# A change to a kernel

A Trainium2 kernel in Tile. Each change is traced through the code before it is run; then its result is given, and at the end why.

## The inputs

From the reference program:

~~~python
D_MODEL = 1024
BATCH = 1
SEQ = 512
DEPTH = 1
DEC_BATCH = 1
DEC_SEQ = 2048
PAST_LEN = 128
HEAD_DIM = 64
DIFF_HEADS = D_MODEL // (4 * HEAD_DIM)
DIFF_VDIM = 2 * HEAD_DIM
DIFF_WIDTH = DIFF_HEADS * DIFF_VDIM
SWA_HEADS = D_MODEL // (2 * HEAD_DIM)
SWA_KV_HEADS = SWA_HEADS // 4
SWA_GROUP = SWA_HEADS // SWA_KV_HEADS
SWA_WIDTH = SWA_HEADS * HEAD_DIM
MIX_WIDTH = DIFF_WIDTH + SWA_WIDTH
WINDOW = 128
BLOCK = 128
QBLOCK = 128
N_EXPERTS = 16
EXPERT_FF = 1024
CAPACITY_FACTOR = 2
ROPE_THETA = 10000.0
EPS = 1e-6
W_DQ = DIFF_HEADS * 2 * HEAD_DIM
W_DK = DIFF_HEADS * 2 * HEAD_DIM
W_DV = DIFF_WIDTH
W_SQ = SWA_HEADS * HEAD_DIM
W_SK = SWA_KV_HEADS * HEAD_DIM
W_SV = SWA_KV_HEADS * HEAD_DIM
IN_WIDTH = W_DQ + W_DK + W_DV + W_SQ + W_SK + W_SV
kernel_name = "hymba_diff_band_gqa_expert_choice_encoder"
_drawn_inputs = setup_inputs
def setup_inputs(seed: int = 0) -> dict:
    key = jax.random.key(seed)
    ks = jax.random.split(key, 24)
    f32 = jnp.float32
    nrm = lambda k, shape, s: jax.random.normal(k, shape, f32) * s
    gain = lambda k, shape: 1.0 + 0.05 * jax.random.normal(k, shape, f32)
    return {
        "x_prompt": nrm(ks[0], (BATCH, SEQ, D_MODEL), 1.0),
        "x_sample": nrm(ks[1], (DEC_BATCH, DEC_SEQ, D_MODEL), 1.0),
        "attn_norm": gain(ks[2], (DEPTH, D_MODEL)),
        "w_in": nrm(ks[3], (DEPTH, D_MODEL, IN_WIDTH), D_MODEL ** -0.5),
        "diff_q_norm": gain(ks[4], (DEPTH, HEAD_DIM)),
        "diff_k_norm": gain(ks[5], (DEPTH, HEAD_DIM)),
        "lambda_q1": nrm(ks[6], (DEPTH, HEAD_DIM), 0.1),
        "lambda_k1": nrm(ks[7], (DEPTH, HEAD_DIM), 0.1),
        "lambda_q2": nrm(ks[8], (DEPTH, HEAD_DIM), 0.1),
        "lambda_k2": nrm(ks[9], (DEPTH, HEAD_DIM), 0.1),
        "diff_subln": gain(ks[10], (DEPTH, DIFF_VDIM)),
        "swa_q_norm": gain(ks[11], (DEPTH, HEAD_DIM)),
        "swa_k_norm": gain(ks[12], (DEPTH, HEAD_DIM)),
        "swa_sink": nrm(ks[13], (DEPTH, SWA_HEADS), 0.5),
        "w_out": nrm(ks[14], (DEPTH, MIX_WIDTH, D_MODEL), MIX_WIDTH ** -0.5),
        "ffn_norm": gain(ks[15], (DEPTH, D_MODEL)),
        "w_router": nrm(ks[16], (DEPTH, D_MODEL, N_EXPERTS), D_MODEL ** -0.5),
        "w_gate": nrm(ks[17], (DEPTH, N_EXPERTS, D_MODEL, EXPERT_FF), D_MODEL ** -0.5),
        "w_up": nrm(ks[18], (DEPTH, N_EXPERTS, D_MODEL, EXPERT_FF), D_MODEL ** -0.5),
        "w_down": nrm(ks[19], (DEPTH, N_EXPERTS, EXPERT_FF, D_MODEL), EXPERT_FF ** -0.5),
    }
def setup_inputs(seed=0):
    import zlib
    import numpy as np
    out = dict(_drawn_inputs(seed))
    spreads = {}
    factors = {'lambda_q1': 87.24,
     'lambda_k2': 100.924,
     'swa_q_norm': 6.672,
     'swa_k_norm': 8.0,
     'swa_sink': 8.0,
     'lambda_k1': 3.313}
    for name, (base, spread) in spreads.items():
        noise = np.random.default_rng([zlib.crc32(name.encode()), seed]).standard_normal(out[name].shape)
        drawn = base * np.exp(spread * noise) if base else spread * noise
        out[name] = __import__('jax').numpy.asarray(drawn.astype(out[name].dtype))
    for name, factor in factors.items():
        out[name] = (out[name] * factor).astype(out[name].dtype)
    return out
~~~

## The kernel

This version passes the check below. Parts that the changes do not touch are left out, as marked.

~~~python
import math
from contextlib import ExitStack
import concourse.bass as bass
import concourse.tile as tile
from concourse import mybir
from concourse.masks import make_identity
F32 = mybir.dt.float32
F32R = mybir.dt.float32r
BF = mybir.dt.bfloat16
I32 = mybir.dt.int32
AF = mybir.ActivationFunctionType
OP = mybir.AluOpType
AX = mybir.AxisListType.X
PSUM = bass.MemoryType.PSUM
DRAM = bass.MemoryType.DRAM
P = 128
D = 1024
KD = D // P
HD = 64
NS, NP = 16, 4
NB = NS + NP
T = NB * P
HEADS = 4
E = 16
CS, CP = 256, 64
NTOK = CS + CP
FF = 1024
# ... lines 28 to 31 left out
class Plan:
# ... lines 33 to 37 left out
        for name, n, key in s.listed(ring):
# ... lines 39 to 45 left out
        for name, n, key in s.listed(ring):
# ... lines 47 to 60 left out
    def run(s):
        n = len(s.ops)
        after = [[] for _ in range(n)]
# ... lines 64 to 68 left out
        for i in range(n):
            if not left[i]:
                wait.setdefault(s.ops[i][0], []).append(i)
        order = []
        for _ in range(n):
# ... lines 74 to 84 left out
            for j in after[i]:
# ... lines 86 to 88 left out
                if not left[j]:
                    wait.setdefault(s.ops[j][0], []).append(j)
        for t, i in sorted(order):
            s.ops[i][2](*s.ops[i][3])
def hybrid_encoder_kernel(tc, a, out_s, out_p):
    nc = tc.nc
    ctx = ExitStack()
    def pool(stack, name, bufs=1, space=None, side=None):
        if space is DRAM:
            return stack.enter_context(tc.tile_pool(name=name, bufs=bufs, space=space))
        kw = {} if space is None else {"space": space}
        if side is not None:
            kw["side"] = side
        return stack.enter_context(tc.tile_pool(name=name, bufs=bufs, reuse_waits="tile", **kw))
    with ctx:
# ... lines 104 to 112 left out
        n2s_d = dram.tile([NS * P, D], F32, name="n2s_d")
        n2p_d = dram.tile([NP * P, D], F32, name="n2p_d")
# ... lines 115 to 117 left out
        ident = cst.tile([P, P], F32, name="ident")
        ones = cst.tile([P, P], BF, name="ones")
        tri = cst.tile([P, P], BF, name="tri")
# ... lines 121 to 124 left out
        iota_s = cst.tile([P, CS], BF, name="iota_s")
        iota_p = cst.tile([P, 2 * CP], BF, name="iota_p")
# ... lines 127 to 133 left out
        def split_w(hi, lo, raw, gain=None):
            if gain is None:
                nc.scalar.activation(hi, raw, AF.Copy)
                nc.vector.tensor_sub(lo, raw, hi.bitcast(F32))
            else:
                nc.scalar.activation(hi, raw, AF.Copy, scale=gain)
                nc.vector.scalar_tensor_tensor(lo, raw, gain, hi.bitcast(F32), op0=OP.mult, op1=OP.subtract)
        def mm3(out, xh, xl, wh, wl, start, stop):
            nc.tensor.matmul(out, xh, wh, start=start, stop=False)
            nc.tensor.matmul(out, xh, wl, start=False, stop=False)
            nc.tensor.matmul(out, xl, wh, start=False, stop=stop)
        def posblk(b):
            return b if b < NS else b - NS
        with ExitStack() as st:
# ... lines 148 to 164 left out
                return [(p or xsp).tile([P, KD, P], F32R, name=f"x{c}", bufs=1 if p else 2) for c in "hl"]
# ... lines 166 to 181 left out
                raw = wr.tile([P, 4, 512], F32, name="wraw")
# ... lines 183 to 190 left out
                    t = xtp.tile([P, NS, HD], F32, name="cs", tag="xtok")
# ... lines 192 to 244 left out
                hl = wk.tile([P, HEADS, 2, P], F32R, name="hl")
# ... lines 246 to 279 left out
            Z, R, X = {}, {}, {}
# ... lines 281 to 503 left out
                sm = SM[b, h] = smp.tile([P, 3 * P], F32, name="sm", bufs=7)
# ... lines 505 to 538 left out
                    PT[b, c] = ptp.tile([P, 2, 3, 2, P], F32R, name="pt")
# ... lines 540 to 590 left out
            def at(dt, f, *args):
                events.append((clock[0] + dt, len(events), f, args))
            def tick(dt):
                clock[0] += dt
                while True:
                    due = [e for e in events if e[2] is not None and e[0] <= clock[0]]
                    if not due:
                        return
                    e = min(due, key=lambda e: e[:2])
                    events[e[1]] = (e[0], e[1], None, None)
                    e[2](*e[3])
# ... lines 602 to 619 left out
            def band_ops(b, h):
                c, g, odd = h // 2, h // 4, h % 2
                s, m, t, pt, po, o = (b, h, "s"), (b, h, "m"), (b, h, "t"), (b, c, "pt"), (b, g, "po"), (b, g, "o")
# ... lines 623 to 677 left out
        wrw = pool(ctx, "wrE", 2, side="right")
# ... lines 679 to 682 left out
        with ExitStack() as st:
# ... lines 684 to 718 left out
            class Unit:
# ... lines 720 to 732 left out
                def q(u, j):
                    c, half = divmod(j, 2)
# ... lines 735 to 744 left out
                def exp(u, j):
                    c, half = divmod(j, 2)
                    if j == 0:
                        u.pr = {}
                        u.sm = wk.tile([P, 2, 2], F32, name="csum")
                    if half == 0:
                        u.pr[c] = pp.tile([P, NS * P], F32, name=f"p{c}", bufs=3 - c)
                    nc.scalar.activation(u.pr[c][:, half * 1024:(half + 1) * 1024], u.S.pop(j), AF.Exp,
                                         bias=u.mx[:, c, 2:], scale=SCALE, accum_out=u.sm[:, c, half:half + 1])
                def sums(u):
                    u.r = wk.tile([P, 2], F32, name="cr")
                    nc.vector.tensor_add(u.r, u.sm[:, :, 0], u.sm[:, :, 1])
                    u.ratio()
# ... lines 758 to 770 left out
                def t(u, g):
                    u.pt = ps1.tile([P, 4, P], F32, name="cpt")
# ... lines 773 to 828 left out
            class Prompt(Unit):
# ... lines 830 to 842 left out
                def exp(u):
                    u.pr = [pp.tile([P, NP * P], F32, name=f"p{c}") for c in range(2)]
# ... lines 845 to 861 left out
            def load_wo(c, h):
                raw = wo_raw[c, h] = wrw.tile([P, 2048], F32, name="wraw")
# ... lines 864 to 886 left out
                return [mxp.tile([P, KD, P], F32R, name=f"mt{c}") for c in "hl"]
# ... lines 888 to 895 left out
            def first_split(i):
                src = first["t"] if i < 2 else MX[0][1]
                hi, lo = (t[:, i // 2 * 4:i // 2 * 4 + 4] for t in MT[0])
# ... lines 899 to 908 left out
            H, N2, NT_, MT, MX, RT, first = ({} for _ in range(7))
# ... lines 910 to 916 left out
            def plan_values(h):
                pl.op(-1, "load", 5, load_values, h, w=[("v", h)], ring=("vd", 2, ("v", h)))
            stream = [(h, i) for h in range(HEADS) for i in range(NS // 4)]
            plan_queries(*stream.pop(0))
            plan_keys(0)
            plan_values(0)
            plan_queries(*stream.pop(0))
            plan_keys(1)
            late = NS * (HEADS - 1)
            for h in range(HEADS):
                for i in range(NS):
                    if h * NS + i == late + NS - 3:
                        pl.op(-1, "load", 2, first_mx, w=["mx"], r=[("st", late + j) for j in range(4)])
                        pl.op(late + NS - 4, "pe", 0.44, first_t, r=["mx"], w=["mt"], ring=("t", 1, "mt"))
                        for j, (e, d) in enumerate((("act", 0.5), ("dve", 0.6), ("act", 0.6), ("pool", 1.25))):
                            pl.op(late + NS - 4, e, d, first_split, j, r=["mx", "mt"] + [("ms", j - 1)] * (j % 2), w=[("ms", j)])
                    Unit(h * NS + i, h, i).plan(pl)
                    if i % 4 == 3 and stream:
                        plan_queries(*stream.pop(0))
# ... lines 936 to 939 left out
            for c in range(2):
                for h in range(2):
                    raw = ("wr", c, h)
                    pl.op(-1, "load", 3, load_wo, c, h, w=[raw], ring=("wr", 2, raw))
                    for k in range(0 if c else 4):
                        hi, n = ("wh", h, k), late + 4 + 4 * h + k
                        pl.op(n, "act", 0.6, split_wo_h, c, h, k, r=[raw, ("wh", 0, 0)], w=[hi], ring=None if h + k else ("kd0", 1, hi))
                        pl.op(n, "pool", 1.25, split_wo_l, c, h, k, nc.gpsimd, r=[raw, hi], w=[("wl", h, k)])
            for k in range(KD):
                pl.op(late + NS + 8, "pe", 0.64, first_out, k, r=[("wl", 1, 3), ("ms", 3 if k > 3 else 1)], w=["out"],
                      ring=None if k else ("s", 3, "out"))
            pl.op(late + NS + 8, "dve", 0.6, first_add, r=["out", "mx"])
            pl.run()
        affs = keep.tile([P, NS, E], F32, name="affs")
        affp = keep.tile([P, NP, E], F32, name="affp")
        slots = keep.tile([P, NS, E], F32, name="slots")
        slotp = keep.tile([P, NP, E], F32, name="slotp")
        auxs = keep.tile([P, NS, E, 5], BF, name="auxs")
        auxp = keep.tile([P, NP, E, 5], BF, name="auxp")
        tk = pool(ctx, "topk", side="right")
        bits = 3
        nj = (1 << bits) - 1
        steps = tk.tile([P, 30 // bits, nj], I32, name="steps")
        def choose(aff, slot, nb, C, nm):
# ... lines 964 to 971 stand in the diff
            base = wk.tile([P, nj, E], I32, name="base" + nm, bufs=1)
            nc.vector.memset(th, 0)
            cf = cand.bitcast(F32)
            def over(x):
                return x[:, None, :].to_broadcast([P, nj, E])
            for i in range(30 // bits):
                bit = 30 - bits * (i + 1)
                step = steps[:, i, :, None].to_broadcast([P, nj, E])
                if i == 0:
                    nc.vector.tensor_tensor(cand, over(th), step, op=OP.bitwise_or)
                else:
                    nc.vector.tensor_tensor(cand, over(r), base, op=OP.bitwise_or)
                nc.vector.tensor_tensor(cmp, aff[:, None].to_broadcast([P, nj, nb, E]),
                                        cf[:, :, None, :].to_broadcast([P, nj, nb, E]), op=OP.is_ge)
                if i:
                    nc.vector.tensor_tensor(th, th, r, op=OP.bitwise_or)
                if bit:
# ... lines 989 to 995 stand in the diff
                with nc.allow_low_precision(reason="sums of at most seven equal powers of two are exact"):
                    nc.vector.tensor_reduce(r, t.rearrange("p j e -> p e j"), axis=AX, op=OP.add)
            nc.vector.tensor_tensor(th, th, r, op=OP.bitwise_or)
            thb = th.bitcast(F32)[:, None, :].to_broadcast([P, nb, E])
# ... lines 1000 to 1063 stand in the diff
            wp = pool(st, "wD")
            wk = pool(st, "wkD", 2)
# ... lines 1066 to 1074 stand in the diff
                for k in range(4):
                    nc.tensor.transpose(pt[:, k, :], mx[0][:, k * P:(k + 1) * P], ident)
                split_w(hi[:, :4], lo[:, :4], pt)
                nc.scalar.activation(hi[:, 4:], mx[1], AF.Copy)
                nc.gpsimd.tensor_sub(lo[:, 4:], mx[1], hi[:, 4:].bitcast(F32))
                return hi, lo
            def slow(b):
                return NS <= b < NB - 1
            def split_n(b):
                src = N2[b]
                pt = ps.tile([P, KD, P], F32, name="dpt")
                for k in range(KD):
                    nc.tensor.transpose(pt[:, k, :], src[:, k * P:(k + 1) * P], ident)
                hi = wk.tile([P, KD, P], F32R, name="nth", bufs=1)
                lo = wk.tile([P, KD, P], F32R, name="ntl", bufs=1)
                split_w(hi, lo, pt)
                NT_[b] = hi, lo
            def where(b):
                return (out_s, n2s_d, b, affs) if b < NS else (out_p, n2p_d, b - NS, affp)
            def outproj(b, c):
                mh, ml = MT[b]
                cs = slice(c * 512, (c + 1) * 512)
                o = ps.tile([P, 512], F32, name="do", bufs=2)
                for k in range(KD):
                    mm3(o, mh[:, k, :], ml[:, k, :], wo[c][:, 0, k], wo[c][:, 1, k], k == 0, k == KD - 1)
                    tick(1)
                h = H[b]
                nc.vector.tensor_add(h[:, cs], o, h[:, cs])
            def norm2(b):
                out, n2d, r, aff = where(b)
# ... lines 1105 to 1111 stand in the diff
                if slow(b):
                    nc.scalar.activation(n2, h, AF.Copy, scale=s[:, 2:3])
# ... lines 1114 to 1139 stand in the diff
                nc.vector.tensor_scalar(sm[:, 1:2], sm[:, 0:1], -1.0, None, op0=OP.mult)
                nc.scalar.activation(lg, lg, AF.Exp, bias=sm[:, 1:2], accum_out=sm[:, 2:3])
                nc.vector.reciprocal(sm[:, 3:4], sm[:, 2:3])
                nc.vector.tensor_scalar(aff[:, r, :], lg, sm[:, 3:4], None, op0=OP.mult)
            bcast_row(ffn_g, a["ffn_norm"], D)
            nc.sync.dma_start(wrr, a["w_router"].rearrange("(k p) e -> p k e", p=P))
            for h in range(2):
                for k in range(4):
# ... lines 1148 to 1153 stand in the diff
                    try:
                        next(gens[0])
                    except StopIteration:
                        gens.pop(0)
            for h in range(2):
                load_prompt(h)
# ... lines 1160 to 1166 stand in the diff
                    load_res(b + 1)
                if b == 0:
                    for j in range(HEADS * NP):
                        at(14 + 18 * j, lambda j=j: Prompt(0, j // NP, j % NP).start())
                    for h in range(2, HEADS):
                        at(72 * h - 50, load_prompt, h)
                if b == NS + 1:
                    rest.close()
                    wsp = pool(ctx, "wsE", 3, side="right")
# ... lines 1176 to 1194 stand in the diff
                tick(1)
# ... lines 1196 to 1264 stand in the diff
            def first_turn(x, q):
                if q < 4:
                    pt = ps.tile([P, 2, 2 * P], F32, name="pt0", tag=f"gu{q % 2}")
                    ks, ts = slice(2 * q, 2 * q + 2), slice(0, 2 * P)
                else:
                    pt = ps.tile([P, KD, CP], F32, name="pt0", tag="dn")
                    ks, ts = slice(0, KD), slice(2 * P, NT)
                for i, k in enumerate(range(ks.start, ks.stop)):
                    for gi, (t0, n) in enumerate(groups):
# ... lines 1274 to 1281 stand in the diff
                pt = ps.tile([P, 512], F32, name="pt", bufs=1)
                for gi, (t0, n) in enumerate(groups):
# ... lines 1284 to 1316 stand in the diff
                        fs = slice((f % 4) * 512, (f % 4 + 1) * 512)
                        if gi < 2:
                            ts = slice(gi * P, (gi + 1) * P)
                            mm3(p, x.hh[:, f, ts], x.hl[:, f, ts], wh[:, fs], wl[:, fs], f == 0, f == KD - 1)
                        else:
# ... lines 1322 to 1386 stand in the diff
    v = {k: np.asarray(x) for k, x in inputs.items()}
    x = np.ascontiguousarray(np.concatenate([v["x_sample"][0], v["x_prompt"][0]], axis=0))
    w_in = v["w_in"][0]
    a = {"x": x}
    a["xT"] = x.reshape(NB, P, KD, P).transpose(0, 3, 2, 1)
    a["w_in"] = w_in[:, :2048].reshape(KD, P, 4, 512).transpose(2, 1, 0, 3)
    a["w_in_kv"] = w_in[:, 2048:].reshape(KD, P, 256).transpose(1, 0, 2)
    for n in ("attn_norm", "diff_q_norm", "diff_k_norm", "lambda_q1", "lambda_k1", "lambda_q2", "lambda_k2",
              "diff_subln", "swa_q_norm", "swa_k_norm", "swa_sink", "w_out", "ffn_norm", "w_router"):
        a[n] = v[n][0]
    a["attn_norm"] = a["attn_norm"].reshape(KD, P).T
    gu = np.stack([v["w_gate"][0], v["w_up"][0]], axis=0)
    a["w_gu"] = gu.reshape(2, E, KD, P, FF // P, P).transpose(1, 4, 3, 0, 2, 5).reshape(E, FF // P, P, 2048)
    a["w_dn"] = v["w_down"][0].reshape(E, 2, 4, P, 2, 512).transpose(0, 4, 1, 3, 2, 5).reshape(E, 2, 2, P, 2048)
    inv = (np.float32(1.0) / (10000.0 ** (np.arange(0, HD, 2) / HD)).astype(np.float32)).astype(np.float32)
    ang = np.arange(NS * P, dtype=np.float32)[:, None] * inv[None, :]
    ang = np.concatenate([ang, ang], axis=-1).astype(np.float64)
    sgn = np.where(np.arange(HD) < HD // 2, -1.0, 1.0)
    cs = np.stack([np.cos(ang), np.sin(ang) * sgn]).astype(np.float32)
    a["cos_sin"] = cs.reshape(2, NS, P, HD).transpose(2, 0, 1, 3)
    return {k: np.ascontiguousarray(x) for k, x in a.items()}
def kernel(**inputs):
    import numpy as np
    import concourse.bacc as bacc
    from concourse.bass_utils import run_bass_kernel_spmd
# ... lines 1412 to 1415 left out
    outs = [nc.dram_tensor(f"out_{i}_dram", s, mybir.dt.from_np(np.dtype(d)), kind="ExternalOutput").ap()
            for i, (s, d) in enumerate(_OUTS)]
# ... lines 1418 to 1422 left out
~~~

## The check

Each version is built for the chip and then run in the instruction-level simulator with its race detector on. The run must end, and the outputs must be finite and agree with the reference within bounds. A version can fail by a data race, a semaphore race, a deadlock, NaN or inf, wrong values, a read of memory that it has not written, or a refusal by the build. The simulator fills memory that was never written with NaN and refuses most reads of bytes that still belong to an earlier tile. Tile gives a tile its slot at its first write; tiles of one tag take their slots in the order in which the code first writes them, while other ready work may be reordered; a deadlock over slots is found when the kernel is built.

## Change 1, to the kernel above

~~~diff
--- before.py
+++ after.py
@@ -964,8 +964,7 @@
             wk = tk
             th = wk.tile([P, E], I32, name="th" + nm, bufs=1)
             cand = wk.tile([P, nj, E], I32, name="cand" + nm, bufs=1)
-            size = max(2 * nj, 16) * nb * E // 4
-            cmp = wk.tile([P, size], F32, name="cmp" + nm, tag="cmp" + nm, bufs=1).bitcast(BF)
+            cmp = wk.tile([P, 8 * nb * E], BF, name="cmp" + nm, bufs=1)
             cmp = cmp[:, :nj * nb * E].rearrange("p (j b e) -> p j b e", j=nj, b=nb)
             t = wk.tile([P, nj, E], F32, name="t" + nm, bufs=1)
             r = wk.tile([P, E], I32, name="r" + nm, bufs=1)
@@ -989,7 +988,7 @@
                     nc.vector.tensor_tensor(base, over(th), steps[:, i + 1, :, None].to_broadcast([P, nj, E]),
                                             op=OP.bitwise_or)
                 yield
-                cv = small_ps()[:, :nj * E].rearrange("p (j e) -> p j e", e=E)
+                cv = cnt_ps()[:, :nj * E].rearrange("p (j e) -> p j e", e=E)
                 for b in range(nb):
                     nc.tensor.matmul(cv, ones, cmp[:, :, b, :], start=(b == 0), stop=(b == nb - 1))
                 nc.vector.tensor_scalar(t, cv, float(C), float(1 << bit), op0=OP.is_ge, op1=OP.mult)
@@ -1000,64 +999,121 @@
             m = wk.tile([P, 2, nb, E], BF, name="gteq" + nm, bufs=1)
             nc.vector.tensor_tensor(m[:, 0], aff, thb, op=OP.is_gt)
             nc.vector.tensor_tensor(m[:, 1], aff, thb, op=OP.is_equal)
+            cnt = wk.tile([P, E], BF, name="cnt" + nm, bufs=1)
+            with nc.allow_low_precision(reason="sums of at most sixteen ones are exact"):
+                nc.vector.tensor_reduce(cnt, m[:, 0].rearrange("p b e -> p e b"), axis=AX, op=OP.add)
             yield
-            n = 2 * nb * E
-            run = wk.tile([P, size], F32, name="run" + nm, tag="cmp" + nm, bufs=1)
-            run = [run[:, i * n:(i + 1) * n].rearrange("p (s b e) -> p s b e", s=2, b=nb) for i in range(2)]
-            def sums(lhs):
-                x = small_ps()[:, :n].rearrange("p (s b e) -> p s b e", s=2, e=E)
-                nc.tensor.matmul(x, lhs, m, start=True, stop=True)
-                return x
-            eng = nc.gpsimd if nb == NS else nc.vector
-            nc.scalar.activation(run[0], sums(ones), AF.Copy)
-            st, cur = 1, 0
-            while st < nb:
-                x, y = run[cur], run[1 - cur]
-                eng.tensor_tensor(y[:, :, st:], x[:, :, st:], x[:, :, :nb - st], op=OP.add)
-                eng.tensor_copy(y[:, :, :st], x[:, :, :st])
-                st, cur = 2 * st, 1 - cur
-            if nb == NS:
-                for _ in range(3):
-                    yield
-            incl, s0 = run[cur], run[1 - cur]
-            pre = sums(tri)
-            nc.vector.tensor_tensor(s0[:, :, 1:], pre[:, :, 1:], incl[:, :, :nb - 1], op=OP.add)
-            nc.vector.tensor_copy(s0[:, :, 0], pre[:, :, 0])
-            nc.vector.tensor_tensor(s0[:, 1], s0[:, 1], incl[:, 0, nb - 1, None, :].to_broadcast([P, nb, E]), op=OP.add)
+            s0 = cnt_ps()[:, :2 * nb * E].rearrange("p (s b e) -> p s b e", s=2, e=E)
+            nc.tensor.matmul(s0, tri, m, start=True, stop=False)
+            for d in range(1, nb):
+                nc.tensor.matmul(s0[:, :, d:], ones, m[:, :, :nb - d], start=False, stop=False)
+            nc.tensor.matmul(s0[:, 1], ones, cnt[:, None, :].to_broadcast([P, nb, E]), start=False, stop=True)
+            sel = wk.tile([P, 2, nb, E], F32, name="sel" + nm, bufs=1)
+            for s in range(2):
+                nc.vector.scalar_tensor_tensor(sel[:, s], s0[:, s], -4096.0, m[:, s], op0=OP.add, op1=OP.mult)
+            nc.vector.scalar_tensor_tensor(slot, sel[:, 0], 4096.0, sel[:, 1], op0=OP.add, op1=OP.add)
             yield
-            for s in range(2):
-                nc.vector.scalar_tensor_tensor(s0[:, s], s0[:, s], -4096.0, m[:, s], op0=OP.add, op1=OP.mult)
-            nc.vector.scalar_tensor_tensor(slot, s0[:, 0], 4096.0, s0[:, 1], op0=OP.add, op1=OP.add)
-            yield
-        def gate_parts(aff, aux, nb, nm):
+        def places(aux, nb):
             nc.gpsimd.tensor_copy(aux[:, :, :, 0], pid_i[:, :nb, None].to_broadcast([P, nb, E]))
             nc.gpsimd.tensor_copy(aux[:, :, :, 1], bid_i[:, :nb, None].to_broadcast([P, nb, E]))
+        def gate_parts(aff, aux, nb, nm):
             r = tk.tile([P, nb, E], F32, name="gres" + nm, bufs=1)
             nc.gpsimd.tensor_copy(aux[:, :, :, 2], aff)
+            yield
             nc.gpsimd.tensor_sub(r, aff, aux[:, :, :, 2])
+            yield
             nc.gpsimd.tensor_copy(aux[:, :, :, 3], r)
+            yield
             nc.gpsimd.tensor_sub(r, r, aux[:, :, :, 3])
+            yield
             nc.gpsimd.tensor_copy(aux[:, :, :, 4], r)
+            yield
+        FC = FF // P
         chunks = []
         for e in range(E):
-            chunks += [a["w_gu"][e, f] for f in range(FF // P)]
-            chunks += [a["w_dn"][e, half, q] for half in range(2) for q in range(2)]
-        state = {"load": 0, "split": 0, "raw": {}, "w": {}}
+            one = [((e, f), a["w_gu"][e, f]) for f in range(FC)]
+            one += [((e, FC + q), a["w_dn"][e, q // 2, q % 2]) for q in range(4)]
+            if e == 1:
+                both = zip(one[:FC], chunks[:FC])
+                one = [*(c for pair in both for c in pair), *one[FC:FC + 2], *chunks[FC:FC + 2], *one[FC + 2:], *chunks[FC + 2:]]
+            chunks += one
+        raws, split, loaded = [], {}, [0]
         def w_load():
-            i = state["load"]
-            if i < len(chunks):
+            if loaded[0] < len(chunks):
+                key, src = chunks[loaded[0]]
                 raw = wrw.tile([P, 2048], F32, name="wraw")
-                nc.sync.dma_start(raw, chunks[i])
-                state["raw"][i] = raw
-                state["load"] += 1
-        def w_split():
-            i = state["split"]
-            if i < len(chunks):
-                hi = wsp.tile([P, 2048], F32R, name="whi")
-                lo = wsp.tile([P, 2048], F32R, name="wlo")
-                split_w(hi, lo, state["raw"].pop(i))
-                state["w"][i] = (hi, lo)
-                state["split"] += 1
+                nc.sync.dma_start(raw, src)
+                raws.append((key, raw))
+                loaded[0] += 1
+        def w_split(part=None):
+            if raws:
+                key, raw = raws[0]
+                if not part:
+                    split[key] = [wsp.tile([P, 2048], F32R, name=f"w{c}") for c in ("hi", "lo")]
+                hi, lo = split[key]
+                if part is None:
+                    split_w(hi, lo, raw)
+                else:
+                    cs = slice(part * 512, (part + 1) * 512)
+                    nc.scalar.activation(hi[:, cs], raw[:, cs], AF.Copy)
+                    nc.gpsimd.tensor_sub(lo[:, cs], raw[:, cs], hi[:, cs].bitcast(F32))
+                if part is None or part == 3:
+                    raws.pop(0)
+        NT = NTOK
+        groups = [(0, P), (P, P), (2 * P, CP)]
+        class Exp:
+            pass
+        def onehot_s(x, b0=0, b1=NS):
+            if b0 == 0:
+                oh = wrw.tile([P, 2048], F32, name="wraw").bitcast(BF) if x.e == 0 else wkE.tile([P, NS * CS], BF, name="oh", bufs=1)
+                x.oh = oh.rearrange("p (b c) -> p b c", b=NS)
+            for b in range(b0, b1):
+                nc.vector.tensor_scalar(x.oh[:, b, :], iota_s, slots[:, b, x.e:x.e + 1], None, op0=OP.is_equal)
+        def onehot_p(x):
+            x.ohp = wkE.tile([P, NP, 2 * CP], BF, name="ohp", bufs=1)
+            for b in range(NP):
+                nc.vector.tensor_scalar(x.ohp[:, b, :], iota_p, slotp[:, b, x.e:x.e + 1], None, op0=OP.is_equal)
+        def pick(x, g0, g1):
+            e = x.e
+            if g0 == 0:
+                x.idx = tk.tile([P, 3], I32, name="idx", bufs=3)
+                x.gate = tk.tile([P, 3], F32, name="gate", bufs=3)
+                x.xes = {}
+            pa = cnt_ps()
+            pav = pa[:, :24].rearrange("p (g c) -> p g c", g=3)
+            for gi in range(g0, g1):
+                nb = NS if gi < 2 else NP
+                for b in range(nb):
+                    lhs = x.oh[:, b, gi * P:(gi + 1) * P] if gi < 2 else x.ohp[:, b, :]
+                    rhs = (auxs if gi < 2 else auxp)[:, b, e, :]
+                    nc.tensor.matmul(pav[:, gi, :5], lhs, rhs, start=(b == 0), stop=(b == nb - 1))
+            gs = slice(g0, g1)
+            ax = tk.tile([P, 3, 5], F32, name="ax", bufs=2)
+            nc.vector.tensor_copy(ax[:, gs], pav[:, gs, :5])
+            nc.vector.scalar_tensor_tensor(x.idx[:, gs], ax[:, gs, 1], float(P), ax[:, gs, 0], op0=OP.mult, op1=OP.add)
+            nc.vector.tensor_reduce(x.gate[:, gs], ax[:, gs, 2:5], axis=AX, op=OP.add)
+            if x.e == 0 and g0 == 0:
+                xs = wrw.tile([P, 2048], F32, name="wraw")
+            for gi in range(g0, g1):
+                n = groups[gi][1]
+                if x.e == 0 and gi < 2:
+                    xe = x.xes[gi] = xs[:, gi * D:(gi + 1) * D]
+                else:
+                    xe = x.xes[gi] = wkE.tile([P, D], F32, name=f"xe{gi}", bufs=1)
+                nc.gpsimd.indirect_dma_start(
+                    out=xe[:n, :], out_offset=None, in_=(n2s_d if gi < 2 else n2p_d)[:, :],
+                    in_offset=bass.IndirectOffsetOnAxis(ap=x.idx[:n, gi:gi + 1], axis=0))
+        X = []
+        for e in range(E):
+            x = Exp()
+            x.e = e
+            X.append(x)
+        def first_sample(x):
+            yield from choose(affs, slots, NS, CS, "s")
+            for b in range(0, NS, 8):
+                onehot_s(x, b, b + 8)
+                yield
+            pick(x, 0, 2)
         rest = ExitStack()
         pp = pool(rest, "hD", 2, side="right")
         with ExitStack() as st:
@@ -1066,9 +1122,11 @@
             ps = pss = ps1 = pool(st, "psD", 1, PSUM)
             def small_ps():
                 return ps.tile([P, 512], F32, name="cpo")
+            def cnt_ps():
+                return ps.tile([P, 2, 512], F32, name="s")[:, 0]
             ffn_g = wp.tile([P, D], F32, name="ffn_g")
             wrr = wp.tile([P, KD, E], F32, name="wrr")
-            wrh = wp.tile([P, KD, 2, E], F32R, name="wrh")
+            wrh = tk.tile([P, KD, 2, E], F32R, name="wrh")
             def split_m(mx):
                 hi, lo = mt_tiles()
                 pt = ps.tile([P, 4, P], F32, name="cpt")
@@ -1105,7 +1163,7 @@
                 h = H[b]
                 nc.sync.dma_start(out[r * P:(r + 1) * P, :], h)
                 s = wk.tile([P, 3], F32, name="dst")
-                n2 = wk.tile([P, D], F32, name="n2", bufs=1)
+                n2 = tk.tile([P, D], F32, name="n2")
                 nc.scalar.activation(n2, h, AF.Square, accum_out=s[:, 0:1])
                 nc.vector.tensor_scalar(s[:, 1:2], s[:, 0:1], 1.0 / D, EPS, op0=OP.mult, op1=OP.add)
                 pow_mhalf(s[:, 2:3], s[:, 1:2], 1)
@@ -1114,26 +1172,24 @@
                     nc.gpsimd.tensor_mul(n2, n2, ffn_g)
                 else:
                     nc.vector.scalar_tensor_tensor(n2, h, s[:, 2:3], ffn_g, op0=OP.mult, op1=OP.mult)
-                if b == NB - 1:
-                    slot()
                 nc.sync.dma_start(n2d[r * P:(r + 1) * P, :], n2)
                 N2[b] = n2
-            def router(b):
+            def router(b, pr=None):
                 nh, nl = NT_[b]
-                pr = small_ps()
+                pr = small_ps() if pr is None else pr
                 for j, n in enumerate((nh, nl)):
                     for k in range(KD):
                         nc.tensor.matmul(pr[:2 * E, :P], wrh[:, k].rearrange("p s e -> p (s e)"), n[:, k, :],
                                          start=(j == 0 and k == 0), stop=(j == 1 and k == KD - 1))
-                lt = wk.tile([2 * E, P], F32, name="lt", bufs=1)
+                lt = tk.tile([2 * E, P], F32, name="lt")
                 nc.scalar.activation(lt, pr[:2 * E, :P], AF.Copy)
                 RT[b] = pr, lt
             def router_2(b):
                 out, n2d, r, aff = where(b)
                 pr, lt = RT.pop(b)
                 nc.tensor.transpose(pr[:, P:P + 2 * E], lt, ident[:2 * E, :2 * E])
-                lg = wk.tile([P, E], F32, name="lg")
-                sm = wk.tile([P, 4], F32, name="dsm")
+                lg = tk.tile([P, E], F32, name="lg", bufs=2)
+                sm = tk.tile([P, 4], F32, name="dsm", bufs=2)
                 nc.vector.tensor_copy(lg, pr[:, P + E:P + 2 * E])
                 nc.vector.tensor_add(lg, lg, pr[:, P:P + E])
                 nc.vector.tensor_reduce(sm[:, 0:1], lg, axis=AX, op=OP.max)
@@ -1148,6 +1204,7 @@
                     split_wo_h(1, h, k)
                     split_wo_l(1, h, k, nc.vector)
             split_w(wrh[:, :, 0, :], wrh[:, :, 1, :], wrr)
+            SLOTS = (3, 8, 12, 17), (3, 8, 12, 17), (2, 6, 10, 12, 14, 17)
             gens = []
             def slot():
                 if gens:
@@ -1160,7 +1217,7 @@
             for i in range(30 // bits):
                 for j in range(nj):
                     at(40 + i, nc.gpsimd.memset, steps[:, i, j:j + 1], (j + 1) << (30 - bits * (i + 1)))
-            for b in range(NB + 1):
+            for b in range(NB):
                 if b + 2 < NB:
                     MX[b + 2] = load_mx(b + 2)
                 if b + 1 < NB:
@@ -1176,19 +1233,27 @@
                 if b >= 1:
                     if slow(b - 1):
                         at(12, split_n, b - 1)
-                    if b < NB:
-                        t = 15 if slow(b - 1) else 13
-                        at(t, router, b - 1)
-                        at(t + 2, router_2, b - 1)
+                    t = 15 if slow(b - 1) else 13
+                    at(t, router, b - 1)
+                    at(t + 2, router_2, b - 1)
                     if b == NS:
-                        at(16, lambda: gens.append(choose(affs, slots, NS, CS, "s")))
-                at(3, slot)
-                at(10, slot)
-                if b < NB - 1:
-                    at(17, slot)
+                        gens.append(first_sample(X[0]))
+                        parts = gate_parts(affs, auxs, NS, "s")
+                        at(17, slot)
+                if b > NS:
+                    for t in SLOTS[b - NS - 1]:
+                        at(t, slot)
+                    at(9, next, parts, None)
+                    at(14, next, parts, None)
+                if b == 2:
+                    at(3, places, auxs, NS)
+                    at(9, places, auxp, NP)
+                if NS < b < NB - 1:
+                    for i in range(4):
+                        at(1 + 4 * i, w_split, i)
                 if b == 0:
                     tick(8)
-                elif b < NB:
+                else:
                     outproj(b, 0)
                 if b >= 1 and not slow(b - 1):
                     split_n(b - 1)
@@ -1196,69 +1261,21 @@
                 if b + 1 < NB:
                     MT[b + 1] = split_m(MX[b + 1])
                 tick(1)
-                if b < NB:
-                    outproj(b, 1)
-                    norm2(b)
-                else:
-                    tick(8)
-                    router(b - 1)
-                    router_2(b - 1)
-                if b == NB - 3:
+                outproj(b, 1)
+                norm2(b)
+                if b == 1:
                     w_load()
                     w_load()
-                if b == NB - 1:
-                    w_split()
-                    w_split()
-                    w_load()
-                    w_load()
-            gate_parts(affs, auxs, NS, "s")
-            gate_parts(affp, auxp, NP, "p")
+            while gens:
+                slot()
         stay.close()
         pst = pool(ctx, "psT", 1, PSUM)
-        def small_ps():
+        def cnt_ps():
             return pst.tile([P, 512], F32, name="cnt")
         with ExitStack() as st:
-            wk = pool(st, "wkE", 2)
+            wk = wkE = pool(st, "wkE", 2)
             xp = pool(st, "xE", 2)
             ps = pool(st, "psE", 2, PSUM)
-            NT = NTOK
-            groups = [(0, P), (P, P), (2 * P, CP)]
-            class Exp:
-                pass
-            def onehot_s(x, b0=0, b1=NS):
-                if b0 == 0:
-                    x.oh = wk.tile([P, NS, CS], BF, name="oh", bufs=1)
-                for b in range(b0, b1):
-                    nc.vector.tensor_scalar(x.oh[:, b, :], iota_s, slots[:, b, x.e:x.e + 1], None, op0=OP.is_equal)
-            def onehot_p(x):
-                x.ohp = wk.tile([P, NP, 2 * CP], BF, name="ohp", bufs=1)
-                for b in range(NP):
-                    nc.vector.tensor_scalar(x.ohp[:, b, :], iota_p, slotp[:, b, x.e:x.e + 1], None, op0=OP.is_equal)
-            def pick(x, g0, g1):
-                e = x.e
-                if g0 == 0:
-                    x.idx = wk.tile([P, 3], I32, name="idx")
-                    x.gate = wk.tile([P, 3], F32, name="gate")
-                    x.xes = {}
-                pa = small_ps()
-                pav = pa[:, :24].rearrange("p (g c) -> p g c", g=3)
-                for gi in range(g0, g1):
-                    nb = NS if gi < 2 else NP
-                    for b in range(nb):
-                        lhs = x.oh[:, b, gi * P:(gi + 1) * P] if gi < 2 else x.ohp[:, b, :]
-                        rhs = (auxs if gi < 2 else auxp)[:, b, e, :]
-                        nc.tensor.matmul(pav[:, gi, :5], lhs, rhs, start=(b == 0), stop=(b == nb - 1))
-                gs = slice(g0, g1)
-                ax = wk.tile([P, 3, 5], F32, name="ax")
-                nc.vector.tensor_copy(ax[:, gs], pav[:, gs, :5])
-                nc.vector.scalar_tensor_tensor(x.idx[:, gs], ax[:, gs, 1], float(P), ax[:, gs, 0], op0=OP.mult, op1=OP.add)
-                nc.vector.tensor_reduce(x.gate[:, gs], ax[:, gs, 2:5], axis=AX, op=OP.add)
-                for gi in range(g0, g1):
-                    n = groups[gi][1]
-                    xe = x.xes[gi] = wk.tile([P, D], F32, name=f"xe{gi}", bufs=1)
-                    nc.gpsimd.indirect_dma_start(
-                        out=xe[:n, :], out_offset=None, in_=(n2s_d if gi < 2 else n2p_d)[:, :],
-                        in_offset=bass.IndirectOffsetOnAxis(ap=x.idx[:n, gi:gi + 1], axis=0))
             def new_x(x):
                 x.xh = xp.tile([P, KD, NT], F32R, name="xeh")
                 x.xl = xp.tile([P, KD, NT], F32R, name="xel")
@@ -1274,8 +1291,12 @@
                         if ts.start <= t0 < ts.stop:
                             t0 -= ts.start
                             nc.tensor.transpose(pt[:, i, t0:t0 + n], x.xes[gi][:n, k * P:(k + 1) * P], ident[:n, :n])
-                nc.scalar.activation(x.xh[:, ks, ts], pt, AF.Copy)
-                nc.vector.tensor_sub(x.xl[:, ks, ts], pt, x.xh[:, ks, ts].bitcast(F32))
+                if q == 4:
+                    x.xp = xp.tile([P, KD, 2 * CP], F32R, name="xp", bufs=1)
+                    x.hp = xp.tile([P, KD, 2 * CP], F32R, name="hp", bufs=1)
+                    split_w(x.xp[:, :, :CP], x.xp[:, :, CP:], pt)
+                else:
+                    split_w(x.xh[:, ks, ts], x.xl[:, ks, ts], pt)
             def turn(x, k):
                 if k == 0:
                     new_x(x)
@@ -1284,33 +1305,62 @@
                     nc.tensor.transpose(pt[:, t0:t0 + n], x.xes[gi][:n, k * P:(k + 1) * P], ident[:n, :n])
                 nc.scalar.activation(x.xh[:, k, :], pt[:, :NT], AF.Copy)
                 nc.vector.tensor_sub(x.xl[:, k, :], pt[:, :NT], x.xh[:, k, :].bitcast(F32))
-            def gate_up(x, f, mid):
-                wh, wl = state["w"].pop(x.e * 12 + f)
+            def gate_up(x, f, n, mid, step):
+                wh, wl = split.pop((x.e, f))
                 wh = wh.rearrange("p (s k f) -> p s k f", s=2, f=P)
                 wl = wl.rearrange("p (s k f) -> p s k f", s=2, f=P)
                 pg = []
                 for s in range(2):
                     p = ps.tile([P, 512], F32, name=f"gu{s}")
                     for k in range(KD):
-                        nc.tensor.matmul(p[:, :NT], wh[:, s, k, :], x.xh[:, k, :], start=(k == 0), stop=False)
-                        nc.tensor.matmul(p[:, :NT], wh[:, s, k, :], x.xl[:, k, :], start=False, stop=False)
-                        nc.tensor.matmul(p[:, :NT], wl[:, s, k, :], x.xh[:, k, :], start=False, stop=(k == KD - 1))
+                        mm3(p[:, :n], wh[:, s, k, :], wl[:, s, k, :], x.xh[:, k, :n], x.xl[:, k, :n], k == 0, k == KD - 1)
+                        step()
                     pg.append(p)
                     if s == 0:
-                        w_split()
-                        w_load()
                         mid()
                 hr = wk.tile([P, NT], F32, name="hr")
-                nc.scalar.activation(hr, pg[0][:, :NT], AF.Silu)
-                nc.vector.tensor_mul(hr, hr, pg[1][:, :NT])
-                nc.scalar.activation(x.hh[:, f, :NT], hr, AF.Copy)
+                nc.scalar.activation(hr[:, :n], pg[0][:, :n], AF.Silu)
+                nc.vector.tensor_mul(hr[:, :n], hr[:, :n], pg[1][:, :n])
+                nc.scalar.activation(x.hh[:, f, :n], hr[:, :n], AF.Copy)
                 nc.vector.tensor_sub(x.hl[:, f, :], hr[:, :2 * P], x.hh[:, f, :2 * P].bitcast(F32))
-                nc.vector.tensor_sub(x.hh[:, f, NT:], hr[:, 2 * P:], x.hh[:, f, 2 * P:NT].bitcast(F32))
-            def down(x, half):
-                ws = [state["w"].pop(x.e * 12 + 8 + 2 * half + q) for q in range(2)]
+                if n == NT:
+                    nc.vector.tensor_sub(x.hh[:, f, NT:], hr[:, 2 * P:], x.hh[:, f, 2 * P:NT].bitcast(F32))
+            def gate_up_p(x, f):
+                wh, wl = (w.rearrange("p (s k f) -> p k s f", s=2, f=P) for w in split.pop((x.e, f)))
+                p = ps.tile([P, 512], F32, name="dn")[:, :2 * P]
+                for k in range(KD):
+                    nc.tensor.matmul(p, x.xp[:, k], wh[:, k], start=(k == 0), stop=False)
+                    nc.tensor.matmul(p, x.xp[:, k], wl[:, k], start=False, stop=(k == KD - 1))
+                g = x.g = wk.tile([P, 2 * P], F32, name="gup", bufs=1)[:CP]
+                nc.scalar.activation(g, p[CP:], AF.Copy)
+                nc.vector.tensor_add(g, g, p[:CP])
+            def gate_up_p2(x, f):
+                pt = ps.tile([P, 512], F32, name="pt0", tag="dn")
+                for s in range(2):
+                    nc.tensor.transpose(pt[:, s * CP:(s + 1) * CP], x.g[:, s * P:(s + 1) * P], ident[:CP, :CP])
+                hr = wk.tile([P, NT], F32, name="hr")[:, :CP]
+                nc.scalar.activation(hr, pt[:, :CP], AF.Silu)
+                nc.vector.tensor_mul(hr, hr, pt[:, CP:2 * CP])
+                nc.scalar.activation(x.hp[:, f, :CP], hr, AF.Copy)
+                nc.vector.tensor_sub(x.hp[:, f, CP:], hr, x.hp[:, f, :CP].bitcast(F32))
+            def down_p(x, half):
                 if half == 0:
-                    x.ys = [wk.tile([P, D], F32, name=f"y{gi}", bufs=1) for gi in range(3)]
-                for gi in range(3):
+                    x.yp = tk.tile([P, D], F32, name="n2")
+                p = ps.tile([P, 512], F32, name="dn")
+                for q in range(2):
+                    wh, wl = split.pop((x.e, FC + 2 * half + q))
+                    for f in range(4):
+                        fs = slice(f * 512, (f + 1) * 512)
+                        for i, w in enumerate((wh, wl)):
+                            nc.tensor.matmul(p, x.hp[:, 4 * q + f], w[:, fs], start=(q == f == i == 0), stop=(q == 1 and f == 3 and i == 1))
+                    w_split()
+                    w_load()
+                nc.vector.tensor_scalar(x.yp[:, half * 512:(half + 1) * 512], p, x.gate[:, 2:3], None, op0=OP.mult)
+            def down(x, half, ngr=3, step=lambda: None):
+                ws = [split.pop((x.e, FC + 2 * half + q)) for q in range(2)]
+                if half == 0:
+                    x.ys = [wk.tile([P, D], F32, name=f"y{gi}", bufs=1) for gi in range(ngr)]
+                for gi in range(ngr):
                     p = ps.tile([P, 512], F32, name="dn")
                     for f in range(KD):
                         wh, wl = ws[f // 4]
@@ -1322,65 +1372,115 @@
                             hs = x.hh[:, f, 2 * P:]
                             nc.tensor.matmul(p, hs, wh[:, fs], start=(f == 0), stop=False)
                             nc.tensor.matmul(p, hs, wl[:, fs], start=False, stop=(f == KD - 1))
-                    if gi != 1:
+                        step()
+                    if gi != 1 or ngr == 2:
                         w_split()
                         w_load()
                     nc.vector.tensor_scalar(x.ys[gi][:, half * 512:(half + 1) * 512], p, x.gate[:, gi:gi + 1], None, op0=OP.mult)
-            def scatter(x):
-                for gi in range(3):
-                    idx = x.idx[:, gi:gi + 1]
-                    if gi < 2:
-                        nc.gpsimd.indirect_dma_start(
-                            out=out_s, out_offset=bass.IndirectOffsetOnAxis(ap=idx, axis=0),
-                            in_=x.ys[gi], in_offset=None, compute_op=OP.add)
-                    else:
-                        for hf in range(2):
-                            nc.gpsimd.indirect_dma_start(
-                                out=out_p, out_offset=bass.IndirectOffsetOnAxis(ap=idx[:CP], axis=0),
-                                in_=x.ys[gi][hf * CP:(hf + 1) * CP, :], in_offset=None, compute_op=OP.add)
-            X = []
-            for e in range(E):
-                x = Exp()
-                x.e = e
-                X.append(x)
-            def first_sample(x):
-                yield from gens[0]
-                for b in range(0, NS, 8):
-                    onehot_s(x, b, b + 8)
+            def scatter(idx, y, out):
+                nc.gpsimd.indirect_dma_start(out=out, out_offset=bass.IndirectOffsetOnAxis(ap=idx, axis=0),
+                                             in_=y, in_offset=None, compute_op=OP.add)
+            def scatter_s(x):
+                for gi in range(2):
+                    scatter(x.idx[:, gi:gi + 1], x.ys[gi], out_s)
+            def scatter_p(x, y):
+                for hf in range(2):
+                    scatter(x.idx[:CP, 2:3], y[hf * CP:(hf + 1) * CP, :], out_p)
+            def last_block(x, y):
+                b = NB - 1
+                hi, lo = (xp.tile([P, KD, NT], F32R, name=n)[:, :, :P] for n in ("xeh", "xel"))
+                for g in range(2):
+                    pt = ps.tile([P, 4, P], F32, name="pt0", tag="dn")
+                    for k in range(4):
+                        nc.tensor.transpose(pt[:, k, :], N2[b][:, (4 * g + k) * P:(4 * g + k + 1) * P], ident)
+                    split_w(hi[:, 4 * g:4 * g + 4], lo[:, 4 * g:4 * g + 4], pt)
+                NT_[b] = hi, lo
+                yield
+                router(b, ps.tile([P, 512], F32, name="pt", bufs=1))
+                yield
+                router_2(b)
+                for _ in gate_parts(affp, auxp, NP, "p"):
+                    pass
+                yield from choose(affp, slotp, NP, CP, "p")
+                onehot_p(x)
+                onehot_s(y)
+                yield
+                pick(x, 2, 3)
+                onehot_p(y)
+                yield
+                pick(y, 0, 2)
+                yield
+                yield
+                first_turn(x, 4)
+                yield
+                pick(y, 2, 3)
+                yield
+                yield
+                yield
+                for k in range(KD):
+                    turn(y, k)
                     yield
-                pick(x, 0, 2)
-                new_x(x)
-            fs = first_sample(X[0])
-            for _ in choose(affp, slotp, NP, CP, "p"):
-                next(fs, None)
-            for _ in fs:
+            def new_h(x):
+                x.hh = xp.tile([P, KD, NT + CP], F32R, name="hh", bufs=1)
+                x.hl = xp.tile([P, KD, 2 * P], F32R, name="hl", bufs=1)
+            x, y = X[:2]
+            lb = last_block(x, y)
+            next(lb)
+            new_x(x)
+            for q in range(4):
+                first_turn(x, q)
+            w_load()
+            w_load()
+            new_h(x)
+            for f in range(FC):
+                for t in (4, 12):
+                    at(t, next, lb, None)
+                for i in range(4):
+                    at(2 + 4 * i, w_split, i)
+                at(15, w_load)
+                gate_up(x, f, 2 * P, lambda: None, lambda: tick(1))
+            for half in range(2):
+                for t in range(2, 33, 5):
+                    at(t, next, lb, None)
+                down(x, half, 2, lambda: tick(2))
+            for _ in lb:
                 pass
-            onehot_p(X[0])
-            pick(X[0], 2, 3)
-            for q in range(5):
-                first_turn(X[0], q)
-            for e in range(E):
+            scatter_s(x)
+            for e in range(1, E):
                 x = X[e]
                 y = X[e + 1] if e + 1 < E else None
-                x.hh = xp.tile([P, KD, NT + CP], F32R, name="hh", bufs=1)
-                x.hl = xp.tile([P, KD, 2 * P], F32R, name="hl", bufs=1)
-                for f in range(FF // P):
+                new_h(x)
+                for f in range(FC):
                     def mid():
-                        if y is None:
-                            return
-                        if f == 0:
+                        if y is not None and f >= 4:
+                            turn(y, 2 * (f - 4))
+                        w_split()
+                        w_load()
+                        if y is not None and f == 0:
                             onehot_s(y)
                             onehot_p(y)
-                        if f == 2:
+                        if y is not None and f == 2:
                             pick(y, 0, 3)
-                        if f >= 4:
-                            turn(y, 2 * (f - 4))
-                    gate_up(x, f, mid)
+                    gate_up(x, f, NT, mid, lambda: None)
+                    if e == 1:
+                        if f:
+                            gate_up_p2(X[0], f - 1)
+                        gate_up_p(X[0], f)
                     if y is not None and f >= 4:
                         turn(y, 2 * (f - 4) + 1)
+                    if e == 1:
+                        w_split()
+                        w_load()
                 for half in range(2):
                     down(x, half)
-                scatter(x)
+                    if e == 1:
+                        if half == 0:
+                            gate_up_p2(X[0], FC - 1)
+                        down_p(X[0], half)
+                scatter_s(x)
+                scatter_p(x, x.ys[2])
+                if e == 1:
+                    scatter_p(X[0], X[0].yp)
 _OUTS = [((NP * P, D), "float32"), ((NS * P, D), "float32")]
 def _layout(inputs):
     import numpy as np
~~~

### Trace

1. The diff in order.
- `choose`: `cmp` becomes a bf16 tile of `8 * nb * E`. `cnt_ps()` replaces `small_ps()`. The prefix sum moves from `run` buffers to PSUM matmuls, with new tiles `cnt` and `sel`.
- `places` splits off from `gate_parts`, which gains five yields.
- `chunks` carry keys, with expert 0's weights listed again interleaved into expert 1. `w_split` gains quarter parts.
- `onehot_s`, `onehot_p` and `pick` move above D. For expert 0, `oh` and `xs` come from tag `wraw`. `idx`, `gate`, `ax`, `n2`, `lt`, `lg`, `dsm`, `wrh` come from `tk`.
- D runs `range(NB)` with a new slot timetable, and block 19 is finished by `last_block` in E.
- E runs expert 0's sample tokens first. Its prompt tokens run inside e=1 through `gate_up_p`, `gate_up_p2`, `down_p`.

2. Prefix sum. `s0` has 2·16·16 = 512 fp32 columns, one bank. `tri` with `start=True` covers all of it. d=1 adds block b-1 into b, and d=15 adds block 0 into 15; together these add all earlier blocks. The last matmul adds `ones`·`cnt`, the total of greater entries, to the half `s0[:, 1]`, as the old `incl[:, 0, nb - 1]` did. `cnt` is at most 16, exact in bf16, and the reduce is inside `allow_low_precision`. Is it a fault that half 0 never gets `stop=True`? The Trainium skill's PSUM page says that on hardware `last_mm` has no observable effect and a synchronised mid-group read is allowed; that speaks of the chip, not of the simulator. `sel` reads one PSUM and one SBUF input. The values agree with the old ones.

3. `cmp`: 7·16·16 = 1792 bf16 are used of 2048. Sizes close for nb=4 too (448 of 512).

4. PSUM in D. `cnt_ps` takes `[P, 2, 512]` under tag `s`, two banks; with `cpo` 1, `cpt` 1, `dpt` 2, `do` 2 the sum is 8. The Prompt code's own tag names are left out. Could a Prompt hold `s`? An iteration costs 8+1+1+8 = 18 ticks. The last Prompt starts at 14+18·15 = 284, and the first counting matmul is at 17·18+3 = 309. Tile orders a tag's tiles, and if the Prompts' reads of `s` are written before that matmul, a delayed release costs time only.

5. Slot timetable. `choose` yields 10+1+1 = 12 times and `first_sample` adds 2, so the 15th `next` runs `pick`. Calls are 1 (b=16, t=17) + 4 + 4 + 6 = 15, the last at b=19, t=17. Is `affs` complete at the first? `router_2(15)` fires at t=15 of b=16, before 17. `gate_parts` needs five nexts: two at b=17, two at 18, the fifth at b=19, t=9. `pick` at 17 therefore reads finished `auxs`, and `places` wrote columns 0 and 1 at b=2.

6. Ring `wraw`, two slots. At b=1 chunks 0 and 1 load; they split in parts 0..3 at b=17 and b=18, after `wsp` is opened at b=17. `if not part` allocates for 0 and None. At b=19, t=12 `oh` takes chunk 0's slot, and `xs` takes chunk 1's at t=17. 2048 F32 bitcast to 4096 bf16 = 16·256. In E the first `w_load` reuses `oh` after `pick`'s matmuls; the second reuses `xs` after `first_turn(x, q)` for q 0..3, which stands above it. Both readers precede the new writer in code.

7. Split counts, three slots of `whi`/`wlo`. Expert 0 starts with indices 0 and 1 split. Trip f pops f and splits f+2 (parts at 2, 6, 10, 14 of 16 ticks), loading f+4. After f=7 indices through 9 are split. `down` half 0 pops 8, 9 and splits 10, 11; half 1 pops 10, 11 and splits 12, 13.
In e=1 trip 0 pops 12, splits 14, pops 13, splits 15; trip 7 pops 26 and 27 and splits 28, 29. `down` half 0 pops 28, 29 and splits 30, 31. `down_p` pops 30, 31 and splits 32, 33. The second halves consume 32–35 and leave 36, 37.
The order (1,8),(1,9),(0,8),(0,9),(1,10),(1,11),(0,10),(0,11) in `chunks` matches. In e=2, trip f pops 36+f and splits 38+f; later experts repeat this. Each new split takes the slot of the index three below, whose readers stand earlier, for instance 31 over 28 after `gi == 2`. No missing key arises.

8. `last_block`. Its first `next` takes `xeh`/`xel` before `new_x(x)`; `new_x(y)` in `turn(y, 0)` reuses those slots after `router`. `N2[19]` and `wrh` live in `tk`, so closing D does not free them. `x.yp` reuses tag `n2` long after the transposes and output DMA. The `pt` bank is held over one yield between `router` and `router_2`, and no `turn` runs there. `X[0]`'s `xe2` is read in `first_turn(x, 4)` before `pick(y, 2, 3)` rewrites it. `for _ in lb` drains the rest before e=1 needs `x.xp`.

9. `idx` and `gate` have three slots. X0 needs its pair until the end of e=1; X1 and X2 use the other two; X3 is picked in e=2, after `scatter_p(X[0], X[0].yp)`.

10. Prompt path. `x.xp[:, k]` is 64 hi plus 64 lo columns, giving rows 0–63 and 64–127; `g` adds them. The ScalarE copy moves partitions 64–127 to 0–63, both quadrant starts. `transpose` turns [64,128] into [128,64] for gate and up, then `hp` is hi and lo. `down_p` yields hi and lo rows, and two scatters add both. `gup` has one buffer, but `gate_up_p2(f - 1)` reads it before `gate_up_p(f)` writes. One matmul shape deserves a question: output [128,256] against moving [128,2,128]. Both walk 256 columns in the same order, within one bank; the Trainium skill does not say how the builder compares ranks.

11. For e=0, `hh` columns from 256 on are unwritten. `down(x, half, 2, ...)` reads only gi 0 and 1, so none of them is touched.

12. E space. PSUM: `gu0` 2, `gu1` 2, `dn` 2, `pt` 1, `cnt` 1 = 8 banks. SBUF in KiB is about wrE 16, wsE 48, `tk` 20, wkE 37, xE 68, `keep` 6, which is 195 plus constants, under about 208. D's total cannot be formed, but most tiles only moved there and growth is about 3 KiB.

13. Names. `X` is now rebound to a list before D; whether a left-out line that D runs reads the old dict is not visible. `wkE` is unbound in D, but expert 0's branches use `wrw`.

14. No printed line fails. The riskiest new access is `oh` and `xs` in the weight ring, closed by the splits at b=17 and 18 and by `w_load` standing after `first_turn`. Residual risk lies in the operand rank of `gate_up_p` and in D's space. The forecast is that the version passes.

Verdict before the run: it passes the check (chance of passing: 75 in 100).

### Result

The version passed the check.

## Why change 1 passed

A near version deadlocked:

~~~text
DeadlockException: Deadlock detected!
Tile xe2_18774 (needed by I-18777, InstDMACopy from kernel.py::1103) is waiting for a slot of tag 'xe2' (without tag= or offset=, a tile's tag is its name) of pool 'wkE' (bufs=1); all of that tag's slots are held by xe2_18685.
Tile wraw_18830 (needed by I-18831, InstDMACopy from kernel.py::1045) is waiting for a slot of tag 'wraw' (without tag= or offset=, a tile's tag is its name) of pool 'wrE' (bufs=2); all of that tag's slots are held by wraw_18550, wraw_18789.
If the tiles on a line above must be live at the same time, raise bufs= for their tag or give some of them another tag.
  line 1514, in kernel: with tile.TileContext(nc) as tc:
~~~

From that version to this one:

~~~diff
--- before.py
+++ after.py
@@ -1409,8 +1409,12 @@
                 onehot_p(y)
                 yield
-                pick(y, 0, 3)
-                for _ in range(4):
-                    yield
+                pick(y, 0, 2)
+                yield
+                yield
                 first_turn(x, 4)
+                yield
+                pick(y, 2, 3)
+                yield
+                yield
                 yield
                 for k in range(KD):
~~~

Expert 1's prompt gather could most easily have broken the version. `xe = x.xes[gi] = wkE.tile([P, D], F32, name=f"xe{gi}", bufs=1)` gives `xe2` one slot, and `last_block` gathers for both experts. Expert 0's `xe2` is filled by `pick(x, 2, 3)` and last read by the transposes of `first_turn(x, 4)`. The version puts `pick(y, 2, 3)` after that call, so every reader of the old tile precedes the new gather.

The near version ran `pick(y, 0, 3)` before `first_turn(x, 4)`. Its message says `xe2_18774` waits for a slot held by `xe2_18685`: likely expert 1's gather and expert 0's tile.

The second line likely shows a weight load stuck behind the cycle, and the rest of the cycle likely lies in the engines' queues. The gather is a `nc.gpsimd.indirect_dma_start`. By the timetable it falls at t=12 of expert 0's last `gate_up` trip, and the last quarter split, whose `nc.gpsimd.tensor_sub` `down` needs, is written at t=14. `wraw_18789` is numbered after the gather's tile, so it is likely a chunk that `down` splits with a whole `w_split()`, on ScalarE and VectorE; the message does not show what keeps it and `wraw_18550` from release. The transposes that would free `xe2` are written in `down` half 0, behind matmuls that read that last quarter split. The message does not name those engine links.

The deciding rule, a single slot whose holder must be released before the next tile is written, comes from the code's `bufs=1` and from the message.

On a chip. No chip run of this version is shown, and a pass in the simulator leaves that open.

The trace in hindsight. The forecast was right. Step 8 decided it: "`X[0]`'s `xe2` is read in `first_turn(x, 4)` before `pick(y, 2, 3)` rewrites it" is the order the near version lacked. It took one sentence and did not follow the Pool and TensorE queues; step 14 ranked the weight ring riskiest, though the near run broke at `xe2`. A recount gives 15 slot calls, 36 chunks through expert 1, 8 banks in each stage.

The pass settles step 10's doubt about operand rank, and that D's space and step 13's rebound `X` pass this check. Step 4's Prompt claim and step 13 rested on left-out lines; step 12 left constants uncounted.

To carry over. When work for two experts is interleaved through a tag with `bufs=1`, check that the last reader of the first tile is written before the next tile's first write, and follow what else queues behind that write on its engine, such as weight splits that the reader's own engine needs.
